# A change to a kernel

A Trainium2 kernel in Tile. Each change is traced through the code before it is run; then its result is given, and at the end why.

## The reference

~~~python
import jax, jax.numpy as jnp
from jax import lax
import numpy as np
D_MODEL = 2048
BATCH = 1
SEQ = 256
DEPTH = 1
FOX_HEADS = 8
FOX_HD = 128
FOX_WIDTH = FOX_HEADS * FOX_HD
Q_BLOCK = 128
MLSTM_HEADS = 4
MLSTM_DQK = 128
MLSTM_DV = 256
MLSTM_QK_WIDTH = MLSTM_HEADS * MLSTM_DQK
MLSTM_V_WIDTH = MLSTM_HEADS * MLSTM_DV
MLSTM_CHUNK = 64
D_FF = 5632
CONV_W = 3
EPS = 1e-6
OFF_FQ = 0
OFF_FK = OFF_FQ + FOX_WIDTH
OFF_FV = OFF_FK + FOX_WIDTH
OFF_FF = OFF_FV + FOX_WIDTH
OFF_MQ = OFF_FF + FOX_HEADS
OFF_MK = OFF_MQ + MLSTM_QK_WIDTH
OFF_MV = OFF_MK + MLSTM_QK_WIDTH
OFF_MO = OFF_MV + MLSTM_V_WIDTH
OFF_MI = OFF_MO + MLSTM_V_WIDTH
OFF_MF = OFF_MI + MLSTM_HEADS
OFF_GA = OFF_MF + MLSTM_HEADS
OFF_GM = OFF_GA + D_MODEL
D_IN = OFF_GM + D_MODEL
kernel_name = "hybrid_fox_mlstm_convffn"
def rmsnorm(x, g):
    x32 = x.astype(jnp.float32)
    y = x32 * lax.rsqrt(jnp.mean(x32 * x32, axis=-1, keepdims=True) + EPS)
    return (y * g.astype(jnp.float32)).astype(x.dtype)
def forgetting_attention(q, k, v, log_f):
    B, S, H, D = q.shape
    F = jnp.cumsum(log_f, axis=1).transpose(0, 2, 1)
    scale = D ** -0.5
    outs = []
    for blk in range(S // Q_BLOCK):
        q0, q1 = blk * Q_BLOCK, (blk + 1) * Q_BLOCK
        qb = q[:, q0:q1].astype(jnp.float32)
        kb = k[:, :q1].astype(jnp.float32)
        vb = v[:, :q1]
        logits = jnp.einsum('bqhd,bkhd->bhqk', qb, kb) * scale
        logits = logits + F[:, :, q0:q1, None] - F[:, :, None, :q1]
        q_pos = q0 + jnp.arange(Q_BLOCK)
        k_pos = jnp.arange(q1)
        causal = k_pos[None, :] <= q_pos[:, None]
        logits = jnp.where(causal, logits, -jnp.inf)
        p = jax.nn.softmax(logits, axis=-1)
        outs.append(jnp.einsum('bhqk,bkhd->bqhd', p.astype(vb.dtype), vb))
    return jnp.concatenate(outs, axis=1)
def mlstm_chunkwise(q, k, v, i_pre, log_f):
    B, S, H, DK = q.shape
    DV = v.shape[-1]
    L = MLSTM_CHUNK
    NC = S // L
    f32 = jnp.float32
    def chunks(a):
        return a.astype(f32).reshape(B, NC, L, H, a.shape[-1]).transpose(1, 0, 3, 2, 4)
    def gchunks(a):
        return a.astype(f32).reshape(B, NC, L, H).transpose(1, 0, 3, 2)
    qc = chunks(q) * (DK ** -0.5)
    kc, vc = chunks(k), chunks(v)
    ic, fc = gchunks(i_pre), gchunks(log_f)
    causal = jnp.tril(jnp.ones((L, L), dtype=bool))
    def step(carry, inp):
        C, n, m = carry
        qt, kt, vt, it, ft = inp
        b = jnp.cumsum(ft, axis=-1)
        dlog = b[..., :, None] - b[..., None, :] + it[..., None, :]
        dlog = jnp.where(causal, dlog, -jnp.inf)
        inter = b + m[..., None]
        m_row = jnp.maximum(inter, dlog.max(axis=-1))
        s = jnp.einsum('bhtd,bhsd->bhts', qt, kt) * jnp.exp(dlog - m_row[..., None])
        inter_w = jnp.exp(inter - m_row)
        num = inter_w[..., None] * jnp.einsum('bhtd,bhde->bhte', qt, C) + jnp.einsum('bhts,bhse->bhte', s, vt)
        den = inter_w * jnp.einsum('bhtd,bhd->bht', qt, n) + s.sum(axis=-1)
        h = num / jnp.maximum(jnp.abs(den), jnp.exp(-m_row))[..., None]
        bL = b[..., -1]
        w_log = bL[..., None] - b + it
        m_new = jnp.maximum(bL + m, w_log.max(axis=-1))
        decay = jnp.exp(bL + m - m_new)
        ws = jnp.exp(w_log - m_new[..., None])
        C_new = decay[..., None, None] * C + jnp.einsum('bhs,bhsd,bhse->bhde', ws, kt, vt)
        n_new = decay[..., None] * n + jnp.einsum('bhs,bhsd->bhd', ws, kt)
        return (C_new, n_new, m_new), h
    init = (jnp.zeros((B, H, DK, DV), f32), jnp.zeros((B, H, DK), f32), jnp.zeros((B, H), f32))
    _, hs = lax.scan(step, init, (qc, kc, vc, ic, fc))
    return hs.transpose(1, 0, 3, 2, 4).reshape(B, S, H, DV).astype(v.dtype)
def causal_dwconv(u, w, b):
    S = u.shape[1]
    up = jnp.pad(u, ((0, 0), (CONV_W - 1, 0), (0, 0)))
    out = b
    for j in range(CONV_W):
        out = out + up[:, j:j + S] * w[j]
    return out
def setup_inputs(seed: int = 0) -> dict:
    key = jax.random.key(seed)
    ks = jax.random.split(key, 20)
    nrm = lambda k, shape, s: jax.random.normal(k, shape, jnp.float32) * s
    L = DEPTH
    return {
        "x": nrm(ks[0], (BATCH, SEQ, D_MODEL), 1.0),
        "norm1_g": 1.0 + nrm(ks[1], (L, D_MODEL), 0.1),
        "w_in": nrm(ks[2], (L, D_MODEL, D_IN), D_MODEL ** -0.5),
        "fox_f_bias": jnp.linspace(1.0, 4.0, FOX_HEADS, dtype=jnp.float32)[None] + nrm(ks[3], (L, FOX_HEADS), 0.1),
        "q_norm_g": 1.0 + nrm(ks[4], (L, FOX_HD), 0.1),
        "k_norm_g": 1.0 + nrm(ks[5], (L, FOX_HD), 0.1),
        "m_i_bias": nrm(ks[6], (L, MLSTM_HEADS), 0.1),
        "m_f_bias": jnp.linspace(3.0, 6.0, MLSTM_HEADS, dtype=jnp.float32)[None] + nrm(ks[7], (L, MLSTM_HEADS), 0.1),
        "m_norm_g": 1.0 + nrm(ks[8], (L, MLSTM_HEADS, MLSTM_DV), 0.1),
        "w_proj_a": nrm(ks[9], (L, FOX_WIDTH, D_MODEL), FOX_WIDTH ** -0.5),
        "w_proj_m": nrm(ks[10], (L, MLSTM_V_WIDTH, D_MODEL), MLSTM_V_WIDTH ** -0.5),
        "w_out": nrm(ks[11], (L, D_MODEL, D_MODEL), D_MODEL ** -0.5),
        "norm2_g": 1.0 + nrm(ks[12], (L, D_MODEL), 0.1),
        "w_up": nrm(ks[13], (L, D_MODEL, 2 * D_FF), D_MODEL ** -0.5),
        "conv_w": nrm(ks[14], (L, CONV_W, 2 * D_FF), CONV_W ** -0.5),
        "conv_b": nrm(ks[15], (L, 2 * D_FF), 0.02),
        "w_down": nrm(ks[16], (L, D_FF, D_MODEL), D_FF ** -0.5),
    }
def reference(x, norm1_g, w_in, fox_f_bias, q_norm_g, k_norm_g, m_i_bias, m_f_bias,
              m_norm_g, w_proj_a, w_proj_m, w_out, norm2_g, w_up, conv_w, conv_b, w_down):
    B, S, _ = x.shape
    for l in range(DEPTH):
        h = rmsnorm(x, norm1_g[l])
        z = jnp.einsum('bsd,de->bse', h, w_in[l])
        fq = rmsnorm(z[..., OFF_FQ:OFF_FK].reshape(B, S, FOX_HEADS, FOX_HD), q_norm_g[l])
        fk = rmsnorm(z[..., OFF_FK:OFF_FV].reshape(B, S, FOX_HEADS, FOX_HD), k_norm_g[l])
        fv = z[..., OFF_FV:OFF_FF].reshape(B, S, FOX_HEADS, FOX_HD)
        f_logf = jax.nn.log_sigmoid((z[..., OFF_FF:OFF_MQ] + fox_f_bias[l]).astype(jnp.float32))
        a_out = forgetting_attention(fq, fk, fv, f_logf).reshape(B, S, FOX_WIDTH)
        mq = z[..., OFF_MQ:OFF_MK].reshape(B, S, MLSTM_HEADS, MLSTM_DQK)
        mk = z[..., OFF_MK:OFF_MV].reshape(B, S, MLSTM_HEADS, MLSTM_DQK)
        mv = z[..., OFF_MV:OFF_MO].reshape(B, S, MLSTM_HEADS, MLSTM_DV)
        m_o = jax.nn.sigmoid(z[..., OFF_MO:OFF_MI]).reshape(B, S, MLSTM_HEADS, MLSTM_DV)
        m_ipre = (z[..., OFF_MI:OFF_MF] + m_i_bias[l]).astype(jnp.float32)
        m_logf = jax.nn.log_sigmoid((z[..., OFF_MF:OFF_GA] + m_f_bias[l]).astype(jnp.float32))
        hm = mlstm_chunkwise(mq, mk, mv, m_ipre, m_logf)
        m_out = (rmsnorm(hm, m_norm_g[l]) * m_o).reshape(B, S, MLSTM_V_WIDTH)
        g_a = jax.nn.sigmoid(z[..., OFF_GA:OFF_GM])
        g_m = jax.nn.sigmoid(z[..., OFF_GM:D_IN])
        merged = (g_a * jnp.einsum('bse,ed->bsd', a_out, w_proj_a[l])
                  + g_m * jnp.einsum('bse,ed->bsd', m_out, w_proj_m[l]))
        x = x + jnp.einsum('bsd,de->bse', merged, w_out[l])
        h2 = rmsnorm(x, norm2_g[l])
        u = causal_dwconv(jnp.einsum('bsd,df->bsf', h2, w_up[l]), conv_w[l], conv_b[l])
        u_gate, u_val = u[..., :D_FF], u[..., D_FF:]
        x = x + jnp.einsum('bsf,fd->bsd', jax.nn.silu(u_gate) * u_val, w_down[l])
    return x
_drawn_inputs = setup_inputs
def setup_inputs(seed=0):
    import zlib
    import numpy as np
    out = dict(_drawn_inputs(seed))
    spreads = {}
    factors = {'q_norm_g': 3.284, 'k_norm_g': 2.945, 'm_i_bias': 200.0, 'conv_b': 4.05}
    for name, (base, spread) in spreads.items():
        noise = np.random.default_rng([zlib.crc32(name.encode()), seed]).standard_normal(out[name].shape)
        drawn = base * np.exp(spread * noise) if base else spread * noise
        out[name] = __import__('jax').numpy.asarray(drawn.astype(out[name].dtype))
    for name, factor in factors.items():
        out[name] = (out[name] * factor).astype(out[name].dtype)
    return out
~~~

## The kernel

This version passes the check below. Parts that the changes do not touch are left out, as marked.

~~~python
from contextlib import ExitStack
import numpy as np
import concourse.bass as bass
import concourse.tile as tile
from concourse import mybir
from concourse._compat import with_exitstack
from concourse.masks import make_causal_mask, make_identity, make_upper_triangular
F32 = mybir.dt.float32
F32R = mybir.dt.float32r
BF16 = mybir.dt.bfloat16
AF = mybir.ActivationFunctionType
ALU = mybir.AluOpType
AX = mybir.AxisListType
P = 128
D = 2048
S = 256
KD = D // P
FH, FD = 8, 128
MH, MDK, MDV = 4, 128, 256
FOXW = FH * FD
MW = MH * MDV
DFF = 5632
NF = DFF // P
EPS = 1e-6
BIG = 1e30
NG = 16
MOG = (348, 346, 346)
# ... lines 28 to 37 stand in the diff
    const = ctx.enter_context(tc.tile_pool(name="const", bufs=1))
    wpool = ctx.enter_context(tc.tile_pool(name="wpool", bufs=3))
    big = ctx.enter_context(tc.tile_pool(name="big", bufs=1))
    work = ctx.enter_context(tc.tile_pool(name="work", bufs=2))
    dram = ctx.enter_context(tc.tile_pool(name="dram", bufs=1, space=bass.MemoryType.DRAM))
    psacc = ctx.enter_context(tc.tile_pool(name="psacc", bufs=4, space=bass.MemoryType.PSUM))
    psaux = ctx.enter_context(tc.tile_pool(name="psaux", bufs=4, space=bass.MemoryType.PSUM))
    def acc_tile(name):
        return psacc.tile([P, 512], F32, tag="acc", name=name)
    def aux_tile(name):
# ... lines 48 to 54 stand in the diff
    def small(name, shape, bufs=4):
        return work.tile(shape, F32, tag=f"s_{name}", bufs=bufs, name=name)
# ... lines 57 to 63 stand in the diff
    for i in range(8):
        add_chunk(a["w_mog0"][i], 2 * (MOG[0] + MOG[1]))
    add_b(a["w_mog1"], MOG[2])
    def add_pairs(ap, patterns):
        for i, kind in enumerate("".join(patterns)):
            pieces = ("b", "b21", "t13", "t24") if kind == "S" else ("whole", "whole")
            add_chunk(ap[i], 2048, pieces)
    for name in ("w_fox", "w_mqk", "w_mv"):
        add_b(a[name], 512)
# ... lines 73 to 88 stand in the diff
        nc.sync.dma_start(raws[i][:, c], src[:, c])
    def split_sub(j):
        if j >= len(subs_of) or j in subs:
            return
        i, s, kind = subs_of[j]
        load_chunk(i)
        if j < KD:
            put(hT[j][:, 0, :], hT[j][:, 1, :], xT[j], cst[:, C_G1 + j : C_G1 + j + 1])
        n = 512 if kind == "b21" else chunks[i][1] // 2
        raw, sums = raws[i], s_tiles.get("sums")
        if kind == "whole":
# ... lines 100 to 108 stand in the diff
                raw[:, :512].unsqueeze(1).to_broadcast([P, 2, 512]),
                src.rearrange("p (i c) -> p i c", i=2), ALU.subtract,
            )
        elif kind == "b21":
            src = raw[:, 1536:]
            nc.vector.tensor_tensor(sums[:, 1024:1536], raw[:, 1024:1536], sums[:, :512], ALU.subtract)
        elif kind == "t13":
            src = sums[:, :1024]
            nc.vector.tensor_tensor(sums[:, 1536:], raw[:, 1536:], sums[:, 1024:1536], ALU.subtract)
        else:
            src = sums[:, 1024:]
        wh = wpool.tile([P, 1024], F32R, tag="wh", bufs=3, name=f"wh{j}")
        wl = wpool.tile([P, 1024], F32R, tag="wl", bufs=3, name=f"wl{j}")
        nc.scalar.activation(wh[:, :n], src, AF.Copy)
        nc.vector.tensor_tensor(wl[:, :n], src, wh[:, :n].bitcast(F32), ALU.subtract)
        subs[j] = (wh[:, :n], wl[:, :n])
    state = {"sub": 0}
    def next_sub(ahead=2):
        j = state["sub"]
        state["sub"] = j + 1
        i = subs_of[j][0]
        for c in range(i, i + 3):
            load_chunk(c)
        for q in range(j, j + ahead):
            split_sub(q)
        return subs.pop(j)
    tasks = []
    def run_tasks(n):
        for _ in range(min(n, len(tasks))):
            tasks.pop(0)()
# ... lines 139 to 145 stand in the diff
                out=lo, in0=src, scalar=scale, in1=hi.bitcast(F32), op0=ALU.mult, op1=ALU.subtract
            )
    def operand(name, n=KD):
        ts = [a8(f"{name}{i}", [4, 2, S], F32R) for i in range((n + 3) // 4)]
        return [ts[k // 4][:, k % 4] for k in range(n)], [
# ... lines 151 to 157 stand in the diff
        sv = scratch("sv", [P, n * P])
        s2, s3, s4 = (sv[:, i * P : (i + 1) * P] for i in range(3))
        s1 = sv[:, 3 * P :] if keep else a21
        nc.vector.tensor_tensor(s3, a21, a11, ALU.subtract)
        nc.vector.tensor_tensor(s1, a21, a22, ALU.add)
        nc.vector.tensor_tensor(s2, s1, a11, ALU.subtract)
        nc.vector.tensor_tensor(s4, a12, s2, ALU.subtract)
        put(dst[0], dst[1], sv)
    def mm(out, lhsT, rhs, start, stop):
        nc.tensor.matmul(out, lhsT, rhs, start=start, stop=stop)
    def product_b(outs, act, k, wh, wl, first, last):
        for tok in range(2):
            t = slice(tok * P, (tok + 1) * P)
            for o, w in zip(outs[tok], wh):
                mm(o, act[k][:, 1, t], w, first, False)
            for o, w in zip(outs[tok], wh):
                mm(o, act[k][:, 0, t], w, False, False)
            for o, w in zip(outs[tok], wl):
                mm(o, act[k][:, 0, t], w, False, last)
    def block_b(name, act, n_k, n, k0=0, per_chunk=1, pool=acc_tile):
        outs = [[pool(f"{name}_{tok}")[:, :n]] for tok in range(2)]
        for k in range(0, n_k, 2):
            wh, wl = next_sub()
            for q in range(2):
                ws = slice(q * n, (q + 1) * n)
# ... lines 183 to 194 left out
    def half_a(z, act, s, tasks_per_sub=1):
        wh, wl = next_sub()
        products_a(z, act, range(8 * s, 8 * s + 8), wh, wl, s == 0, s == 1)
        run_tasks(tasks_per_sub)
    def block_a(name, act, pool=acc_tile):
        z = pool(name)
        for s in range(2):
            half_a(z, act, s)
        return z
    def s_block(name, pairs, s_ops, pattern, pools, dst, add=True, per_piece=0):
        q = [[pools[0](f"{name}q{tok}{h}") for h in range(2)] for tok in range(2)]
        ps, late, left = {}, [], pattern.count("S")
        n_s = left
        def prod(out, x, w, c, first, last):
            wh, wl = w[0][:, c * 512 : (c + 1) * 512], w[1][:, c * 512 : (c + 1) * 512]
            mm(out, x[1], wh, first, False)
            mm(out, x[0], wh, False, False)
            mm(out, x[0], wl, False, last)
        def piece():
            w = next_sub(3)
            for _ in range(min(2, len(late))):
                late.pop(0)()
            run_tasks(per_piece)
            return w
        def tt(o, x, y):
            late.append(lambda: nc.vector.tensor_tensor(o, x, y, ALU.add))
        for m, kind in enumerate(pattern):
            def op(i, tok):
                t = slice(tok * P, (tok + 1) * P)
                return pairs[m][:, i, 0, t], pairs[m][:, i, 1, t]
            if kind == "p":
                last = m == len(pattern) - 1
                ws = [piece(), piece()] if last else []
                todo = (
                    [(i, tok, h) for h in range(2) for tok in range(2) for i in range(2)] if last
                    else [(i, tok, h) for i in range(2) for h in range(2) for tok in range(2)]
                )
                for i, tok, h in todo:
                    if i == len(ws):
                        ws.append(piece())
                    prod(q[tok][h], op(i, tok), ws[i], 1 - h, m == 0 and i == 0, last and i == 1)
# ... lines 236 to 245 stand in the diff
            w = piece()
            prod(ps[5], s1, w, 0, first, last)
            prod(ps[7], s3, w, 1, first, last)
            w = piece()
            prod(ps[6], s2, w, 0, first, last)
            prod(q[1][0], op(1, 1), w, 1, False, False)
            if not last:
                continue
            c11, c12, c21, c22 = (dst(tok, h) for tok in range(2) for h in range(2))
            u2 = scratch("u2", [P, 512])
            if add:
                u3 = scratch("u3", [P, 512])
                late.append(lambda: nc.scalar.activation(u2, ps[1], AF.Copy))
# ... lines 259 to 266 left out
            else:
                late.append(lambda: nc.scalar.activation(c11, ps[1], AF.Copy))
# ... lines 269 to 273 left out
            f()
        return q
    def halves_added(z):
        t = scratch("sum", [P, S], tag="u1k", bufs=5)
        nc.scalar.activation(t, z[:, S:], AF.Copy)
        nc.vector.tensor_tensor(t, t, z[:, :S], ALU.add)
        return t
    cst = const.tile([P, CST], F32, name="cst")
    rows = const.tile([P, NG], F32, name="rows")
# ... lines 283 to 289 stand in the diff
        )
        load_chunk(i, 0)
        load_chunk(i, 1)
    for i in range(4):
        load_first(i)
    warm = scratch("warm", [P, 512]).bitcast(BF16)[:, :512]
    nc.vector.memset(warm, 0.0)
    ps_warm = aux_tile("ps_warm")
    for _ in range(9):
        nc.tensor.matmul(ps_warm, warm[:, :P], warm, start=True, stop=True)
    first = small("first", [P, 1], 1)
    nc.vector.memset(first, 0.0)
    nc.scalar.activation(first, first, AF.Square)
    ident = const.tile([P, P], F32, name="ident")
    make_identity(nc, ident)
    identb = const.tile([P, P], BF16, name="identb")
    make_identity(nc, identb)
    upper = const.tile([P, P], F32, name="upper")
    make_upper_triangular(nc, upper)
    ones = const.tile([P, P], F32, name="ones")
    nc.gpsimd.memset(ones, 1.0)
    mhalf = const.tile([P, 8], F32, name="mhalf")
    nc.gpsimd.memset(mhalf, -0.5)
    mask_qk = const.tile([P, P], BF16, name="mask_qk")
    make_causal_mask(nc, mask_qk, mask_val=-BIG)
    mask_st = const.tile([P, P], BF16, name="mask_st")
# ... lines 316 to 320 left out
    sel = const.tile([3 * 32, FH, P], BF16, name="sel")
# ... lines 322 to 326 left out
        )
    nFT = const.tile([3 * 32, S], BF16, name="nFT")
    MT = const.tile([3 * 32, S], BF16, name="MT")
    nc.gpsimd.memset(MT, 0.0)
    def bf16_parts(parts, rest):
        for i, p in enumerate(parts):
            nc.vector.tensor_copy(p, rest)
            if i < 2:
                nc.vector.tensor_tensor(rest, rest, p, ALU.subtract)
# ... lines 336 to 357 stand in the diff
            nc.vector.tensor_scalar_mul(dg[:, tok * P : (tok + 1) * P], ident, r[:, tok : tok + 1])
        ps = aux_tile("ps_rb")
        mm(ps[:, :S], ones, dg, True, True)
        nc.scalar.activation(rb, ps[:, :S], AF.Copy)
    og = a8("og", [2, MW])
    g16 = const.tile([P, 2, NG], F32, name="g16")
    def gate_evac(z, n, at, c0):
        for tok in range(2):
            r = r1[:, tok : tok + 1]
            if c0:
                nc.vector.scalar_tensor_tensor(
                    out=g16[:, tok, :], in0=z[tok][:, :NG], scalar=r, in1=rows, op0=ALU.mult,
# ... lines 370 to 375 stand in the diff
        for i in range(4, 8) if k == 0 else ():
# ... lines 377 to 386 stand in the diff
    gate_evac(z2, MOG[2], MOG[0] + MOG[1] - NG, 0)
    at4 = const.tile([P, 2, MH], F32, name="at4")
    em = const.tile([P, 2, MH], F32, name="em")
    logf = const.tile([P, 2, 12], F32, name="logf")
    Fs = const.tile([P, 2, 12], F32, name="Fs")
    aT, rowM = small("aT", [MH, S], 1), small("rowM", [MH, S], 1)
    def gates_a():
        x = g16[:, :, :12]
        e, u, l, c = (small(n, [P, 2, 12], 1) for n in ("ge", "gu", "gl", "gc"))
        nc.vector.scalar_tensor_tensor(
            out=c, in0=x, scalar=-1.0, in1=x, op0=ALU.mult, op1=ALU.min
# ... lines 398 to 401 left out
        nc.vector.scalar_tensor_tensor(
            out=c, in0=u, scalar=-1.0, in1=e, op0=ALU.add, op1=ALU.subtract
        )
        nc.vector.reciprocal(u, u)
        nc.vector.tensor_tensor(c, c, u, ALU.mult)
        nc.vector.tensor_tensor(l, l, c, ALU.subtract)
        nc.vector.scalar_tensor_tensor(
            out=logf, in0=x, scalar=0.0, in1=l, op0=ALU.min, op1=ALU.subtract
        )
    def gates_b():
        ps = aux_tile("ps_F")
# ... lines 413 to 425 left out
        for tok in range(2):
# ... lines 427 to 433 left out
        ps = aux_tile("ps_M")
        for tok in range(2):
# ... lines 436 to 442 left out
        nc.scalar.activation(em, m, AF.Exp, scale=-1.0)
# ... lines 444 to 447 left out
    mv = big.tile([P, 2, MH, MDV + 2], F32, tag="mv", name="mv")
    nc.gpsimd.memset(mv[:, :, :, MDV:], 1.0)
    def transpose4(src, name):
        ps = aux_tile(name)
# ... lines 452 to 454 left out
    def qk_evac(z, dst, b, gcol, scale, name):
        for tok in range(2):
            r = r1[:, tok : tok + 1]
            ss, v, c = (small(n, [P, 4]) for n in ("qss", "qv", "qc"))
            for i in range(4):
                junk = junk_tile(P)
                nc.scalar.activation(
                    junk, z[tok][:, i * P : (i + 1) * P], AF.Square, scale=r,
                    accum_out=ss[:, i : i + 1],
                )
            rsqrt_mean(c, ss, FD, v)
            nc.vector.tensor_scalar_mul(c, c, r)
            qn = scratch("qn", [P, 512])
            nc.vector.tensor_tensor(
                qn.rearrange("p (i d) -> p i d", i=4), z[tok].rearrange("p (i d) -> p i d", i=4),
                c.unsqueeze(2).to_broadcast([P, 4, FD]), ALU.mult,
            )
            def finish(tok=tok, qn=qn):
                ps = transpose4(qn, f"ps_{name}{b}{tok}")
                g = cst[:, gcol : gcol + 1]
                out = dst[:, 4 * b : 4 * b + 4, tok * P : (tok + 1) * P]
                nc.vector.tensor_scalar(out, ps, g, scale, ALU.mult, ALU.mult)
            tasks.append(finish)
    for b in range(2):
        qk_evac(block_b(f"fq{b}", hT, KD, 512), qT, b, C_QG, FD**-0.5, "q")
    for b in range(2):
# ... lines 481 to 513 stand in the diff
        for tok in range(2):
            nc.scalar.activation(
                fv[:, tok, b * 512 : (b + 1) * 512], z[tok], AF.Copy, scale=r1[:, tok : tok + 1]
            )
    am, _ = operand("am")
    live = {}
    def fox0(h):
        ps = aux_tile(f"ps_s{h}")
        for q0, n, o in ((0, P, 0), (P, S, P)):
            out = ps[:, o : o + n]
            mm(out, qT[:, h, q0 : q0 + P], kT[:, h, :n], True, False)
            mm(out, sel[:, h, :], nFT[:, :n], False, False)
            mm(ps[:, o + q0 : o + q0 + P], identb, mask_qk, False, True)
        live["s", h] = ps
    def fox1(h):
        ps = live.pop(("s", h))
        p = scratch("p", [P, 512])
        nm, sm = small("nm", [P, 2]), small("sm", [P, 2])
        for i, sl in enumerate((slice(0, P), slice(P, P + S))):
            nc.vector.tensor_reduce(nm[:, i : i + 1], ps[:, sl], AX.X, ALU.max, negate=True)
            nc.scalar.activation(
                p[:, sl], ps[:, sl], AF.Exp, bias=nm[:, i : i + 1], accum_out=sm[:, i : i + 1]
            )
        nc.vector.reciprocal(sm, sm)
# ... lines 538 to 542 left out
        ps = aux_tile(f"ps_t{h}")
# ... lines 544 to 552 left out
        ps = aux_tile(f"ps_o{h}")
# ... lines 554 to 563 left out
    for dst, scale, name in ((mqT, MDK**-0.5, "mq"), (mkT, 1.0, "mk")):
# ... lines 565 to 571 left out
        for tok in range(2):
# ... lines 573 to 577 left out
        ps, pm = aux_tile(f"ps_ks{h}"), aux_tile(f"ps_km{h}")
# ... lines 579 to 584 left out
        ps, pm = live.pop(("ks", h))
# ... lines 586 to 600 left out
    def ml3(h):
        out = live.pop(("n", h))
        dn, ss, v, c = (small(n, [P, 2]) for n in ("dn", "nss", "nv", "nc"))
        mo = scratch("mo", [P, 512])
        for tok in range(2):
# ... lines 606 to 613 left out
        for tok in range(2):
            t = slice(tok, tok + 1)
            junk = junk_tile(MDV)
# ... lines 617 to 621 left out
        for tok in range(2):
# ... lines 623 to 630 left out
        ps = aux_tile(f"ps_mt{h}")
        for tok in range(2):
# ... lines 633 to 641 left out
    tasks.extend([lambda m=m: gate_sums(m) for m in g_sums])
    gates = []
    for b in range(4):
        gt = a8(f"gate{b}", [2, 1024])
        pools = (acc_tile, aux_tile) if b % 2 == 0 else (aux_tile, acc_tile)
        dst = lambda tok, h, gt=gt: gt[:, tok, h * 512 : (h + 1) * 512]
# ... lines 648 to 661 left out
    def merged_pair(m, ms):
        ps = (aux_tile if m < 6 else acc_tile)(f"ps_m{m}")
# ... lines 664 to 673 left out
        nc.scalar.activation(v, ps, AF.Copy)
        t = wo_tile[:, wo_sums.index(m)]
        put_sums(v, (t[:, 0], t[:, 1]), False)
        put_pair(mT_pairs[m], v)
# ... lines 678 to 680 left out
    for b in range(4):
        if b % 2 == 0:
            mg = a8(f"mg{b}", [2, 2, 512])
        ms = [mg[:, b % 2, tok] for tok in range(2)]
        c = slice(b % 2 * 512, (b % 2 + 1) * 512)
        for g in range(2):
            z = block_b(f"p{g}{b}", am, 8, 512, k0=8 * g)
            for tok in range(2):
                gt = gates[2 * g + b // 2][:, tok, c]
                if g == 0:
                    nc.vector.tensor_tensor(ms[tok], z[tok], gt, ALU.mult)
                else:
                    t = scratch("mt", [P, 512])
                    nc.vector.tensor_tensor(t, z[tok], gt, ALU.mult)
                    nc.vector.tensor_tensor(ms[tok], ms[tok], t, ALU.add)
        tasks.extend([lambda m=m, ms=ms: merged_pair(m, ms) for m in (2 * b, 2 * b + 1)])
    x2 = [a8(f"x2{tok}", [D]) for tok in range(2)]
# ... lines 698 to 716 stand in the diff
        if b == 1:
            late_tasks = list(tasks)
            tasks.clear()
        q = s_block(f"wo{b}", mT_pairs, wo_ops, WO_PAIRS, pools, dst, True, 1 - b)
        if b == 1:
            for f in late_tasks:
                f()
        for h in range(2):
# ... lines 725 to 804 stand in the diff
                nc.vector.tensor_tensor(v, v, q[tok][h], ALU.add)
                c = c0 + h * 512
                nc.sync.dma_start(a["out"][tok * P : (tok + 1) * P, c : c + 512], v)
def _blocks(w, n, kt=4):
    k, cols = w.shape
    w = w.reshape(k // (kt * P), kt, P, cols // n, n).transpose(3, 0, 2, 1, 4)
    return np.ascontiguousarray(w).reshape(-1, P, kt * n)
def _pairs(w):
    k, n = w.shape
    w = w.reshape(k // (2 * P), 2, P, n // 1024, 2, 512)[:, :, :, :, ::-1]
    return np.ascontiguousarray(w.transpose(3, 0, 2, 1, 4, 5)).reshape(-1, P, 2048)
def _layout(i):
    w_in = np.asarray(i["w_in"])[0]
    o = np.cumsum([0, FOXW, FOXW, FOXW, FH, MH * MDK, MH * MDK, MW, MW, MH, MH, D, D])
    part = [w_in[:, o[n] : o[n + 1]] for n in range(12)]
    fq, fk, fv, ff, mq, mk, mv, mo, mi, mf, ga, gm = part
    mog = np.concatenate([ff, mf, mi, mo], axis=1)
# ... lines 822 to 833 stand in the diff
    )
    rows = np.concatenate(
        [np.asarray(i[n]).reshape(1, -1) for n in ("fox_f_bias", "m_f_bias", "m_i_bias")],
        axis=1,
    )
    return {
        "x": x,
        "xT": x.reshape(S, KD, P).transpose(2, 1, 0),
        "cst": cst,
        "rows": rows,
        "w_mog0": _blocks(mog[:, : MOG[0] + MOG[1]], MOG[0] + MOG[1], kt=2),
        "w_mog1": _blocks(mog[:, MOG[0] + MOG[1] :], MOG[2]),
        "w_fox": _blocks(np.concatenate([fq, fk, fv], axis=1), 512),
        "w_mqk": _blocks(np.concatenate([mq, mk], axis=1), P, kt=KD),
        "w_mv": _blocks(mv, 512),
# ... lines 849 to 856 stand in the diff
    from concourse.bass_utils import run_bass_kernel_spmd
    nc = bacc.Bacc("TRN2", target_bir_lowering=False, num_devices=1)
    arrays, aps = {}, {}
    for name, v in _layout(inputs).items():
        v = np.ascontiguousarray(v)
        arrays[f"in_{name}"] = v
        aps[name] = nc.dram_tensor(
            f"in_{name}", v.shape, mybir.dt.from_np(v.dtype), kind="ExternalInput"
        ).ap()
    aps["out"] = nc.dram_tensor("out_y", (S, D), F32, kind="ExternalOutput").ap()
# ... lines 867 to 869 left out
    return np.ascontiguousarray(r.results[0]["out_y"]).reshape(1, S, D)
~~~

## The check

Each version is built for the chip and then run in the instruction-level simulator with its race detector on. The run must end, and the outputs must be finite and agree with the reference within bounds. A version can fail by a data race, a semaphore race, a deadlock, NaN or inf, wrong values, a read of memory that it has not written, or a refusal by the build. The simulator fills memory that was never written with NaN and refuses most reads of bytes that still belong to an earlier tile. Tile gives a tile its slot at its first write; tiles of one tag take their slots in the order in which the code first writes them, while other ready work may be reordered; a deadlock over slots is found when the kernel is built.

## Change 1, to the kernel above

~~~diff
--- before.py
+++ after.py
@@ -28,10 +28,20 @@
 PLAIN = "p" * 8
 G_PAIRS = "pSpSpSpp"
 WO_PAIRS = "pSpSpppp"
+UP_PAIRS = "ppSpSppp"
 Y_PAIRS = "ppp" + "Sp" * 7 + "S" + "pppp"
 N_S = Y_PAIRS.count("S")
+N_OUT = 6
+Y_ORDER = list(range(N_OUT, NF // 2)) + list(range(N_OUT))
+Y_KIND = {m: Y_PAIRS[i] for i, m in enumerate(Y_ORDER)}
+W2K = 4
 C_G1, C_G2, C_QG, C_KG, C_MG, C_CONV = 0, 16, 32, 33, 34, 42
 CST = C_CONV + 2 * NF * 4
+class Lazy:
+    def __init__(self, f):
+        self.f = f
+    def __getitem__(self, i):
+        return self.f(i)
 @with_exitstack
 def trunk(ctx: ExitStack, tc: tile.TileContext, a):
     nc = tc.nc
@@ -48,7 +58,7 @@
         return psaux.tile([P, 512], F32, tag="aux", name=name)
     def a8(name, shape, dtype=F32):
         return big.tile([P, *shape], dtype, tag="a8", bufs=15, name=name)
-    def scratch(name, shape, tag="w2k", bufs=4):
+    def scratch(name, shape, tag="w2k", bufs=W2K):
         return work.tile(shape, F32, tag=tag, bufs=bufs, name=name)
     def junk_tile(n):
         return work.tile([P, 512], BF16, tag="junk", bufs=1, name="junk")[:, :n]
@@ -57,7 +67,7 @@
     chunks, subs_of = [], []
     def add_chunk(ap, n, pieces=("whole", "whole")):
         subs_of.extend((len(chunks), i, kind) for i, kind in enumerate(pieces))
-        chunks.append((ap, n, ap.tensor.name))
+        chunks.append((ap, n))
     def add_b(ap, n):
         for i in range(ap.shape[0]):
             add_chunk(ap[i], 4 * n)
@@ -73,16 +83,14 @@
     add_pairs(a["w_g"], [PLAIN] + [G_PAIRS] * 3)
     add_b(a["w_p"], 512)
     add_pairs(a["w_out"], [WO_PAIRS] * 2)
-    n = len(subs_of)
-    add_b(a["w_up"], 512)
-    subs_of[n + 1], subs_of[n + 2] = subs_of[n + 2], subs_of[n + 1]
+    add_pairs(a["w_up"], [UP_PAIRS] * (NF // 4))
     add_pairs(a["w_dn"], [Y_PAIRS] * 2)
-    raws, subs, s_tiles = {}, {}, {"of": None}
+    raws, subs, s_tiles = {}, {}, {}
     n_chunk = len(chunks)
     def load_chunk(i, part=None):
         if i >= n_chunk or (i in raws and part != 1):
             return
-        src, n, _ = chunks[i]
+        src, n = chunks[i]
         if i not in raws:
             raws[i] = wpool.tile([P, 2048], F32, tag="raw", bufs=3, name=f"raw{i}")
         c = slice(0, n) if part is None else slice(part * n // 2, (part + 1) * n // 2)
@@ -100,9 +108,8 @@
             src = raw[:, s * n : (s + 1) * n]
         elif kind == "b":
             src = raw[:, 512:1536]
-            if s_tiles["of"] != chunks[i][2]:
-                s_tiles["of"] = chunks[i][2]
-                s_tiles["sums"] = a8(f"sums{i}", [2048])
+            if not s_tiles:
+                s_tiles["sums"] = a8("sums", [2048])
             sums = s_tiles["sums"]
             nc.vector.tensor_tensor(
                 sums[:, :1024].rearrange("p (i c) -> p i c", i=2),
@@ -139,7 +146,7 @@
     def put(hi, lo, src, scale=None):
         if scale is None:
             nc.scalar.activation(hi, src, AF.Copy)
-            nc.vector.tensor_tensor(lo, src, hi.bitcast(F32), ALU.subtract)
+            return nc.vector.tensor_tensor(lo, src, hi.bitcast(F32), ALU.subtract)
         else:
             nc.scalar.activation(hi, src, AF.Copy, scale=scale)
             nc.vector.scalar_tensor_tensor(
@@ -151,7 +158,7 @@
             ts[m // 2][:, 2 * (m % 2) : 2 * (m % 2) + 2] for m in range(n // 2)
         ]
     def put_pair(pair, src):
-        put(pair[:, :, 0, :], pair[:, :, 1, :], src.rearrange("p (k s) -> p k s", k=2))
+        return put(pair[:, :, 0, :], pair[:, :, 1, :], src.rearrange("p (k s) -> p k s", k=2))
     def put_sums(src, dst, keep):
         a11, a21, a12, a22 = (src[:, i * P : (i + 1) * P] for i in range(4))
         n = 4 if keep else 3
@@ -236,10 +243,10 @@
                 continue
             first, last = left == n_s, left == 1
             left -= 1
+            s1, s2, s3, s4 = s_ops[m]
+            w = piece()
             if first:
                 ps = {i: pools[1](f"{name}p{i}") for i in (1, 5, 7, 6)}
-            s1, s2, s3, s4 = s_ops[m]
-            w = piece()
             prod(ps[1], op(0, 0), w, 0, first, last)
             prod(q[0][1], s4, w, 1, False, False)
             prod(q[0][0], op(1, 0), piece(), 0, False, False)
@@ -283,7 +290,7 @@
     nc.scalar.dma_start(cst[:, :C_CONV], a["cst"][:, :C_CONV])
     xts = [a8(f"xT{i}", [8, S]) for i in range(2)]
     xT = [xts[k // 8][:, k % 8] for k in range(KD)]
-    hT, _ = operand("hT")
+    hT, hT_pairs = operand("hT")
     def load_first(i):
         nc.sync.dma_start(
             xts[i // 4][:, 2 * (i % 4) : 2 * (i % 4) + 2, :], a["xT"][:, 2 * i : 2 * i + 2, :]
@@ -336,22 +343,14 @@
     def rsqrt_mean(out, ss, n, tmp):
         nc.vector.tensor_scalar(tmp, ss, 1.0 / n, EPS, ALU.mult, ALU.add)
         nc.gpsimd.tensor_tensor(out, tmp, mhalf[:, : out.shape[1]], ALU.pow)
-    sq = const.tile([P, S], F32, name="sq")
     rb = const.tile([P, S], F32, name="rb")
     r1, r2 = const.tile([P, 2], F32, name="r1"), const.tile([P, 2], F32, name="r2")
-    def add_square(x, first):
-        if first:
-            nc.scalar.activation(sq, x, AF.Square)
-            return
-        t = scratch("t2", [P, S], tag="u1k", bufs=5)
-        nc.scalar.activation(t, x, AF.Square)
-        nc.gpsimd.tensor_tensor(sq, sq, t, ALU.add)
-    def norm(r):
-        ps = aux_tile("ps_norm")
-        for tok in range(2):
-            mm(ps[:, tok : tok + 1], sq[:, tok * P : (tok + 1) * P], ones[:, :1], True, True)
-        v = small("v", [P, 2], 1)
-        rsqrt_mean(r, ps[:, :2], D, v)
+    def add_squares(ss, x):
+        nc.scalar.activation(junk_tile(512), x, AF.Square, accum_out=ss)
+    def norm(r, ss, n):
+        t, v = small("ss", [P, 2], 1), small("v", [P, 2], 1)
+        nc.vector.tensor_reduce(t, ss, AX.X, ALU.add)
+        rsqrt_mean(r, t, n, v)
     def as_rows(r):
         dg = scratch("dg", [P, S], tag="u1k", bufs=5)
         for tok in range(2):
@@ -370,6 +369,8 @@
                     op1=ALU.add,
                 )
             nc.scalar.activation(og[:, tok, at : at + n - c0], z[tok][:, c0:n], AF.Sigmoid, scale=r)
+    xt = [a8(f"xt{tok}", [D]) for tok in range(2)]
+    ss1 = const.tile([P, 2, 4], F32, name="ss1")
     z = [[acc_tile(f"mog{c}_{tok}")[:, :n] for c, n in enumerate(MOG[:2])] for tok in range(2)]
     for k in range(KD):
         wh, wl = next_sub()
@@ -377,10 +378,15 @@
             load_first(i)
         cols = [slice(0, MOG[0]), slice(MOG[0], MOG[0] + MOG[1])]
         product_b(z, hT, k, [wh[:, c] for c in cols], [wl[:, c] for c in cols], k == 0, k == KD - 1)
-        add_square(xT[k], k == 0)
+        if k == 2:
+            for tok in range(2):
+                nc.gpsimd.dma_start(xt[tok], a["x"][tok * P : (tok + 1) * P, :])
+        if k >= KD // 2:
+            tok, q = divmod(k - KD // 2, 4)
+            add_squares(ss1[:, tok, q : q + 1], xt[tok][:, q * 512 : (q + 1) * 512])
     nc.gpsimd.dma_start(rows, a["rows"].partition_broadcast(P))
     nc.gpsimd.dma_start(cst[:, C_CONV:], a["cst"][:, C_CONV:])
-    tasks.extend([lambda: norm(r1), lambda: as_rows(r1)])
+    tasks.extend([lambda: norm(r1, ss1, D), lambda: as_rows(r1)])
     z2 = block_b("mog2", hT, KD, MOG[2], pool=aux_tile)
     gate_evac([x[0] for x in z], MOG[0], 0, NG)
     gate_evac([x[1] for x in z], MOG[1], MOG[0] - NG, 0)
@@ -481,33 +487,26 @@
         qk_evac(block_b(f"fk{b}", hT, KD, 512), kT, b, C_KG, 1.0, "k")
     _, hN_pairs = operand("hN")
     g_sums = [m for m, kind in enumerate(G_PAIRS) if kind == "S"]
-    g_ops, hv = {}, {}
-    def load_x(m):
-        if m < KD // 2:
-            hv[m] = scratch("hv", [P, 2, S])
-            nc.gpsimd.dma_start(hv[m], a["xT"][:, 2 * m : 2 * m + 2, :])
+    g_ops = {}
+    def whole(pair):
+        v = scratch("gv", [P, 2, S])
+        nc.vector.tensor_tensor(
+            v, pair[:, :, 0, :].bitcast(F32), pair[:, :, 1, :].bitcast(F32), ALU.add
+        )
+        return v
     def normalised(m):
-        load_x(m + 1)
-        v = hv.pop(m)
-        for i in range(2):
-            c = C_G1 + 2 * m + i
-            nc.vector.scalar_tensor_tensor(
-                out=v[:, i, :], in0=v[:, i, :], scalar=cst[:, c : c + 1], in1=rb, op0=ALU.mult,
-                op1=ALU.mult,
-            )
+        v = whole(hT_pairs[m])
+        nc.vector.tensor_tensor(v, v, rb.unsqueeze(1).to_broadcast([P, 2, S]), ALU.mult)
         put_pair(hN_pairs[m], v.rearrange("p k s -> p (k s)"))
     def gate_sums(m):
         i = g_sums.index(m)
         if i % 2 == 0:
             g_ops["tile"] = a8(f"gs{i}", [2, 2, 512], F32R)
-        t, v = g_ops["tile"][:, i % 2], scratch("gv", [P, 2, S])
-        hi, lo = (hN_pairs[m][:, :, l, :].bitcast(F32) for l in range(2))
-        nc.vector.tensor_tensor(v, hi, lo, ALU.add)
+        t, v = g_ops["tile"][:, i % 2], whole(hN_pairs[m])
         put_sums(v.rearrange("p k s -> p (k s)"), (t[:, 0], t[:, 1]), True)
         g_ops[m] = [
             (t[:, 0, c * P : (c + 1) * P], t[:, 1, c * P : (c + 1) * P]) for c in (3, 0, 1, 2)
         ]
-    tasks.append(lambda: load_x(0))
     tasks.extend([lambda m=m: normalised(m) for m in range(KD // 2)])
     for b in range(2):
         z = block_b(f"fv{b}", hT, KD, 512)
@@ -698,19 +697,46 @@
     xs = dram.tile([P, 2, D], F32, name="xs")
     for tok in range(2):
         nc.gpsimd.dma_start(x2[tok], a["x"][tok * P : (tok + 1) * P, :])
-    h2, _ = operand("h2")
+    _, h2_pairs = operand("h2")
     ss2 = const.tile([P, 2, 4], F32, name="ss2")
-    def transposed(k):
-        ps = (aux_tile if k < KD // 2 else acc_tile)(f"ps_h{k}")
+    up_sums = [m for m, kind in enumerate(UP_PAIRS) if kind == "S"]
+    up_tile = big.tile([P, len(up_sums), 2, 3 * P], F32R, tag="mv", name="us")
+    up_ops = {}
+    rs, rho = const.tile([P, 2], F32, name="rs"), const.tile([P, 2], F32, name="rho")
+    xn = {}
+    def scaled(b):
+        xn[b] = a8(f"xn{b}", [2, 1024])
+        for h in range(2):
+            for tok in range(2):
+                c = slice(b * 1024 + h * 512, b * 1024 + (h + 1) * 512)
+                nc.scalar.activation(
+                    xn[b][:, tok, h * 512 : (h + 1) * 512], x2[tok][:, c], AF.Copy,
+                    scale=rs[:, tok : tok + 1],
+                )
+    def transposed(m):
+        b = m // 4
+        ps = (aux_tile if b == 0 else acc_tile)(f"ps_h{m}")
         for i in range(2):
+            c = (2 * m + i) % 8 * P
             for tok in range(2):
                 nc.tensor.transpose(
-                    ps[:, i * S + tok * P : i * S + (tok + 1) * P],
-                    x2[tok][:, (k + i) * P : (k + i + 1) * P], ident,
+                    ps[:, i * S + tok * P : i * S + (tok + 1) * P], xn[b][:, tok, c : c + P], ident
                 )
+        g2 = [cst[:, C_G2 + 2 * m + i : C_G2 + 2 * m + i + 1] for i in range(2)]
+        if m not in up_sums:
+            for i in range(2):
+                put(h2_pairs[m][:, i, 0], h2_pairs[m][:, i, 1], ps[:, i * S : (i + 1) * S], g2[i])
+            return
+        v = scratch("hv", [P, 512])
         for i in range(2):
-            c = C_G2 + k + i
-            put(h2[k + i][:, 0, :], h2[k + i][:, 1, :], ps[:, i * S : (i + 1) * S], cst[:, c : c + 1])
+            t = slice(i * S, (i + 1) * S)
+            nc.scalar.activation(v[:, t], ps[:, t], AF.Copy, scale=g2[i])
+        t = up_tile[:, up_sums.index(m)]
+        put_sums(v, (t[:, 0], t[:, 1]), False)
+        put_pair(h2_pairs[m], v)
+        up_ops[m] = [(h2_pairs[m][:, 0, 0, P:], h2_pairs[m][:, 0, 1, P:])] + [
+            (t[:, 0, c * P : (c + 1) * P], t[:, 1, c * P : (c + 1) * P]) for c in range(3)
+        ]
     for b in range(2):
         pools = (aux_tile, acc_tile) if b == 0 else (acc_tile, aux_tile)
         dst = lambda tok, h, b=b: x2[tok][:, b * 1024 + h * 512 : b * 1024 + (h + 1) * 512]
@@ -725,80 +751,118 @@
             for tok in range(2):
                 v = dst(tok, h)
                 nc.vector.tensor_tensor(v, v, q[tok][h], ALU.add)
-                junk = junk_tile(512)
-                c = 2 * b + h
-                nc.scalar.activation(junk, v, AF.Square, accum_out=ss2[:, tok, c : c + 1])
+                add_squares(ss2[:, tok, 2 * b + h : 2 * b + h + 1], v)
+        if b == 0:
+            norm(rs, ss2[:, :, :2], D // 2)
+        scaled(b)
         for tok in range(2):
             c = slice(b * 1024, (b + 1) * 1024)
             nc.gpsimd.dma_start(xs[:, tok, c], x2[tok][:, c])
-        tasks.extend([lambda k=k: transposed(k) for k in range(8 * b, 8 * b + 8, 2)])
+        tasks.extend([lambda m=m: transposed(m) for m in range(4 * b, 4 * b + 4)])
     def norm2():
-        ss, v = small("ss", [P, 2], 1), small("v", [P, 2], 1)
-        nc.vector.tensor_reduce(ss, ss2, AX.X, ALU.add)
-        rsqrt_mean(r2, ss, D, v)
-    g_tiles, g_pairs = operand("ghl", NF)
+        t = small("rinv", [P, 2], 1)
+        norm(r2, ss2, D)
+        nc.vector.reciprocal(t, rs)
+        nc.vector.tensor_tensor(rho, r2, t, ALU.mult)
     s_dram = dram.tile([P, N_S * 6 * P], F32R, name="s_dram")
-    ubuf = [const.tile([P, S + 2], F32, name=f"u{i}") for i in range(3)]
-    for u in ubuf:
-        nc.gpsimd.memset(u[:, :2], 0.0)
-    def up_evac(f, z):
-        u = ubuf[f % 3]
-        t = halves_added(z)
-        nc.vector.tensor_tensor(u[:, 2:], t, rb, ALU.mult)
-        w = [cst[:, C_CONV + 4 * f + i : C_CONV + 4 * f + i + 1] for i in range(4)]
-        t = scratch("t", [P, S], tag="u1k", bufs=5)
-        nc.scalar.activation(t, u[:, 2:], AF.Identity, scale=w[2], bias=w[3])
-        for i in (1, 0):
-            nc.vector.scalar_tensor_tensor(
-                out=t, in0=u[:, i : i + S], scalar=w[i], in1=t, op0=ALU.mult, op1=ALU.add
-            )
-        return t
-    ups = [aux_tile(f"up{i}") for i in range(2)]
-    half_a(ups[0], h2, 0, 2)
-    tasks.extend([norm2, lambda: as_rows(r2)])
-    half_a(ups[1], h2, 0, 2)
-    half_a(ups[0], h2, 1)
-    half_a(ups[1], h2, 1)
-    n_s = 0
-    for j in range(NF):
+    g_dram = dram.tile([P, N_OUT, 4 * S], F32R, name="g_dram")
+    g_pairs, us, gvs = {}, {}, {}
+    def as_columns(j, c):
+        ps, at = (aux_tile if j // 4 % 2 == 0 else acc_tile)(f"ps_u{j}"), j % 4 * P
+        for h in range(2):
+            for tok in range(2):
+                nc.tensor.transpose(
+                    ps[:, h * S + tok * P : h * S + (tok + 1) * P],
+                    c[:, tok, h * 512 + at : h * 512 + at + P], ident,
+                )
+        us[j] = work.tile([P, 2, S], F32, tag="u2k", bufs=2, name=f"u{j}")
+        nc.scalar.activation(us[j].rearrange("p h s -> p (h s)"), ps, AF.Copy)
+    def convolved(j):
+        u, out = us.pop(j), []
         for i in range(2):
-            z = ups[i] if j == 0 else block_a(f"up{2 * j + i}", h2, aux_tile)
-            t = up_evac(2 * j + i, z)
-            if i == 0:
-                sg = scratch("sg", [P, S], tag="u1k", bufs=5)
-                nc.scalar.activation(sg, t, AF.Silu)
+            f = 2 * j + i
+            w = [cst[:, C_CONV + 4 * f + q : C_CONV + 4 * f + q + 1] for q in range(4)]
+            t = scratch("t", [P, S], tag="u1k", bufs=5)
+            nc.scalar.activation(t, u[:, i, :], AF.Identity, scale=w[2], bias=w[3])
+            for q in (1, 0):
+                d = 2 - q
+                nc.vector.scalar_tensor_tensor(
+                    out=t[:, d:], in0=u[:, i, : S - d], scalar=w[q], in1=t[:, d:], op0=ALU.mult,
+                    op1=ALU.add,
+                )
+            out.append(t)
+        sg = scratch("sg", [P, S], tag="u1k", bufs=5)
+        nc.scalar.activation(sg, out[0], AF.Silu)
+        m = j // 2
         if j % 2 == 0:
-            gv = scratch("gv", [P, 512])
-        nc.vector.tensor_tensor(gv[:, (j % 2) * S : (j % 2 + 1) * S], sg, t, ALU.mult)
+            gvs[m] = scratch("gv", [P, 512])
+        gv = gvs[m]
+        nc.vector.tensor_tensor(gv[:, (j % 2) * S : (j % 2 + 1) * S], sg, out[1], ALU.mult)
         if j % 2 == 0:
-            continue
-        m = j // 2
-        if Y_PAIRS[m] == "S":
-            se = big.tile([P, 2, 3 * P], F32R, tag="mv", name=f"se{m}")
-            put_sums(gv, (se[:, 0], se[:, 1]), False)
+            return
+        if m % 2 == 0:
+            gvs["tile"] = a8(f"ghl{m}", [4, 2, S], F32R)
+        g_pairs[m] = gvs["tile"][:, 2 * (m % 2) : 2 * (m % 2) + 2]
+        if Y_KIND[m] == "S":
+            n = [q for q in Y_ORDER if Y_KIND[q] == "S"].index(m) * 6 * P
+            se = [work.tile([P, 3 * P], F32R, tag="w2k", bufs=W2K, name=f"se{m}_{l}") for l in range(2)]
+            put_sums(gv, se, False)
+            for l in range(2):
+                nc.gpsimd.dma_start(s_dram[:, n + l * 3 * P : n + (l + 1) * 3 * P], se[l])
+        put_pair(g_pairs[m], gv)
+        if m < N_OUT:
             nc.gpsimd.dma_start(
-                s_dram[:, n_s * 6 * P : (n_s + 1) * 6 * P], se.rearrange("p l c -> p (l c)")
-            )
-            n_s += 1
-        put_pair(g_pairs[m], gv)
+                g_dram[:, m], g_pairs[m].rearrange("p k l s -> p (k l s)")
+            )
+    nop = [lambda: None]
+    first_tasks = list(tasks)
+    tasks.clear()
+    tasks.extend(nop * 4 + first_tasks + [norm2])
+    for b in range(NF // 4):
+        pools = (aux_tile, acc_tile) if b % 2 == 0 else (acc_tile, aux_tile)
+        c = a8(f"c{b}", [2, 1024])
+        dst = lambda tok, h, c=c: c[:, tok, h * 512 : (h + 1) * 512]
+        q = s_block(f"up{b}", h2_pairs, up_ops, UP_PAIRS, pools, dst, False, 2)
+        run_tasks(len(tasks))
+        for h in range(2):
+            for tok in range(2):
+                v = dst(tok, h)
+                nc.vector.tensor_tensor(v, v, q[tok][h], ALU.add)
+                nc.scalar.activation(v, v, AF.Copy, scale=rho[:, tok : tok + 1])
+        ts, es = [
+            [lambda j=j, f=f, c=c: f(j, c) if c is not None else f(j) for j in range(4 * b, 4 * b + 4)]
+            for f, c in ((as_columns, c), (convolved, None))
+        ]
+        tasks.extend(nop * 4 + [ts[0]] + nop + [ts[1], es[0], ts[2], ts[3]] + nop + [es[1]])
+        tasks.extend(nop + [es[2]] + nop + [es[3]])
+    for m in range(N_OUT):
+        if m % 2 == 0:
+            t = a8(f"gback{m}", [2, 4 * S], F32R)
+        nc.gpsimd.dma_start(t[:, m % 2], g_dram[:, m])
+        g_pairs[m] = t[:, m % 2].rearrange("p (k l s) -> p k l s", k=2, l=2)
     blocks = []
-    for i in range(N_S * 6 // 16):
+    def load_sums(i):
         t = a8(f"s_ops{i}", [16 * P], F32R)
         nc.gpsimd.dma_start(t, s_dram[:, i * 16 * P : (i + 1) * 16 * P])
-        blocks += [t[:, q * P : (q + 1) * P] for q in range(16)]
-    y_ops = {}
-    for i, m in enumerate(m for m, kind in enumerate(Y_PAIRS) if kind == "S"):
-        g = g_pairs[m]
-        y_ops[m] = [(g[:, 0, 0, P:], g[:, 0, 1, P:])] + [
-            (blocks[6 * i + c], blocks[6 * i + 3 + c]) for c in range(3)
+        blocks.extend(t[:, q * P : (q + 1) * P] for q in range(16))
+    n_sums = N_S * 6 // 16
+    for i in range(n_sums - 1):
+        load_sums(i)
+    tasks.append(lambda: load_sums(n_sums - 1))
+    s_pos = [pos for pos, kind in enumerate(Y_PAIRS) if kind == "S"]
+    def sums_of(pos):
+        g, i = g_pairs[Y_ORDER[pos]], 6 * s_pos.index(pos)
+        return [(g[:, 0, 0, P:], g[:, 0, 1, P:])] + [
+            (blocks[i + c], blocks[i + 3 + c]) for c in range(3)
         ]
+    y_pairs, y_ops = Lazy(lambda pos: g_pairs[Y_ORDER[pos]]), Lazy(sums_of)
     for b in range(2):
         pools = (acc_tile, aux_tile) if b == 0 else (aux_tile, acc_tile)
         xr = big.tile([P, 2, 1024], F32, tag="mv", name=f"xr{b}")
         c0 = b * 1024
         nc.gpsimd.dma_start(xr, xs[:, :, c0 : c0 + 1024])
         dst = lambda tok, h, xr=xr: xr[:, tok, h * 512 : (h + 1) * 512]
-        q = s_block(f"y{b}", g_pairs, y_ops, Y_PAIRS, pools, dst)
+        q = s_block(f"y{b}", y_pairs, y_ops, Y_PAIRS, pools, dst, True, 2)
         for h in range(2):
             for tok in range(2):
                 v = dst(tok, h)
@@ -822,12 +886,12 @@
     x = np.asarray(i["x"])[0]
     kp = lambda v: np.asarray(v).reshape(-1, P).T
     w_up = np.asarray(i["w_up"])[0]
-    halves = lambda w: np.stack(
-        [w[..., :DFF].reshape(*w.shape[:-1], NF, P), w[..., DFF:].reshape(*w.shape[:-1], NF, P)],
-        axis=-2,
-    ).reshape(*w.shape[:-1], 2 * DFF)
+    w_dn = np.asarray(i["w_down"])[0].reshape(NF // 2, 2 * P, D)[Y_ORDER].reshape(DFF, D)
+    def halves(w, n):
+        w = w.reshape(*w.shape[:-1], 2, DFF // n, n).swapaxes(-3, -2)
+        return w.reshape(*w.shape[:-3], 2 * DFF)
     conv = np.concatenate([np.asarray(i["conv_w"])[0], np.asarray(i["conv_b"])], axis=0)
-    conv = halves(conv).reshape(4, 2 * NF, P).transpose(2, 1, 0).reshape(P, -1)
+    conv = halves(conv, P).reshape(4, 2 * NF, P).transpose(2, 1, 0).reshape(P, -1)
     cst = np.concatenate(
         [kp(i["norm1_g"]), kp(i["norm2_g"]), kp(i["q_norm_g"]), kp(i["k_norm_g"]),
          kp(i["m_norm_g"]), conv], axis=1
@@ -849,8 +913,8 @@
         "w_g": _pairs(np.concatenate([ga, gm], axis=1)),
         "w_p": _blocks(np.concatenate([i["w_proj_a"][0], i["w_proj_m"][0]], axis=0), 512),
         "w_out": _pairs(np.asarray(i["w_out"])[0]),
-        "w_up": _blocks(halves(w_up), P, kt=KD),
-        "w_dn": _pairs(np.asarray(i["w_down"])[0]),
+        "w_up": _pairs(halves(w_up, 512)),
+        "w_dn": _pairs(w_dn),
     }
 def kernel(**inputs):
     import concourse.bacc as bacc
~~~

### Trace

1. Hunks in order.
   - Constants: `UP_PAIRS`, `Y_ORDER`, `Y_KIND`, `Lazy`; `put` returns a value.
   - Weights: `w_up` moves to `add_pairs`. One `sums` tile (tag a8) serves all S chunks.
   - `s_block`: `piece()` now runs before the `ps` tiles are named.
   - Norm 1: `sq`/`add_square` are replaced by token-major `xt` (2 a8 tiles), `ss1` and accum_out.
   - `normalised` rebuilds x·g from `hT_pairs` instead of a DMA.
   - Norm 2: split into `rs`, `xn`, `rho`; `up_tile` uses tag mv.
   - Up: `c{b}` (a8), `ps_u`, `u2k` (2 slots), `se` (w2k), `g_dram`, `gback`, `s_ops`.
   - Down: lazy operands. Host layout of `w_up`, `w_dn` changes.

2. Norm 1. At k=8..11 `divmod(k - 8, 4)` gives tok 0, q 0..3; at k=15 it gives tok 1, q 3. All eight columns of `ss1` are written before the `norm(r1, ss1, D)` task. Partition is token, as `r1[:, tok]` expects. `xt` is loaded at k==2, before its first reader at k=8.

3. `normalised`: `hT` is hi + lo of x·g1, through `put` with scale `cst[:, C_G1 + j]`. Times `rb` this equals the old product. `hT` is still read by the later `fv` blocks, so the tiles are alive.

4. Does the half-width norm change values? `rs` comes from `ss2[:, :, :2]` over D//2, after both h of b=0. `xn = x2*rs`, h2 = xnᵀ·g2, then `scale=rho` with rho = r2/rs. The product is x2·r2·g2·W, as in the reference. `norm2` is the ninth task of up0, after the four nops and `transposed(4..7)`, so it runs in piece 5. `rho` is first read after the block.

5. Are the up operands ready? Tasks for m=0..3 are held as `late_tasks` during wo1 and run after it. In up0, nops fill pieces 1 and 2, m=4,5 run in piece 3 and m=6,7 in piece 4. `up_ops[2]` exists before up0 and `up_ops[4]` before pattern position 4. All are written before use in code order.

6. PSUM slots. Even up blocks take q from aux and ps from acc. `ps_u` of an even block uses aux while the next block has q in acc and ps in aux. The old q tiles are evacuated before the tasks. The list is nop×4, ts0, nop, ts1, es0, ts2, ts3, nop, es1, nop, es2, nop, es3. Two per piece puts ts3 (index 9) in piece 5. The first S starts at piece 5 (p and p take four), so all four `ps_u` are named before the four ps tiles. In y0 the S at position 3 is piece 7; block 10's `ps_u` are aux, then ps aux. The order holds there too.

7. `u2k` has two slots, and u0, u1, u2, u3 are written in the order ts0, ts1, [es0], ts2, ts3, [es1]. ts3's copy needs u1's slot, which only es1 releases, later in the code. Is that a cycle? es1 reads u1 and writes u1k, gv, sv, se and a ghl tile; none depends on u3 or on the later ps tiles. Other ready work may be reordered past the blocked copy, so es1 proceeds and frees u1. The `ps_u3` bank simply waits. No cycle.

8. es3 ends in piece 8, and u2 is taken after the last S (pieces 11 to 14). Four fit in four; sv is released by the lo subtraction and gv by `put_pair`, neither needing a fifth slot.

9. a8 has 15 slots. In up10: sums 1, h2 4, c9 and c10 2, ghl for b=3..9 7, in all 14; ghl0, 2, 4 are released by their `g_dram` DMAs. Before y0, after h2 ends: sums 1, c10 1, ghl 7, gback 3, s_ops 2, in all 14. ghl20 in es1 makes 15. `load_sums(2)` is the task after es3, and c10's readers, ts0..ts3, come earlier, so its slot is free: 15 again. The count is exact but in the right order. In the w_p phase sums now stays held: am 4, gates 4, sums 1, mg, growing mT; gates 0 and 2 leave after b=1. The wo_tile line is not printed; a sixteenth tile is not shown.

10. Spill indices. S positions are 3, 5, …, 15, 17, mapping to m = 9, 11, …, 21, 1. The writer's n is the rank of m in `Y_ORDER`; the reader's is `s_pos.index(pos)`: equal. `s_ops1` covers blocks 16..31, whose last writer is m=19 (rank 5, blocks 30..35) in up10, before the load. Rank 6 (m=21) is written in es3 before `load_sums(2)`, which runs in piece 9. Rank 5 is first read at position 13, long after. `g_pairs[20]` exists before position 14. DRAM dependencies are through tiles that Tile tracks.

11. Host layout. `halves(w_up, 512)` gives gate 512 then value 512 per 1024 block, matching `c[:, tok, h*512 + at]`. `halves(conv, P)` gives f = 2j+i. `w_dn` is permuted by `Y_ORDER` in 256-row groups, as the y operands are. Convolution: t[:, d:] += u[:, :S-d]·w[2-d], which is zero padding.

12. Tag mv: mv 8256 bytes, up_tile 2·2·384·4 = 6144, xr 8192, used in turn; xr0 waits for up10. Space: +4096 (u2k), −1024 (sq), −3·1032 (ubuf), that is −24, plus about 56 bytes of small tiles. Growth is close to nothing.

13. Operand rules: transposes take SBUF fp32 to PSUM; `put` from PSUM has one PSUM input; GpSimd pow works on SBUF only. The f32r DMAs go out on the GpSimd queue, where the Trainium skill's DMA page allows casts.

14. The riskiest new access is the write of u3 before u1 is released, together with a8 filled to exactly 15. The first is closed by es1's independence, the second by `tasks.append(lambda: load_sums(n_sums - 1))` following the `c` readers. A pass is forecast, a slot deadlock being the remaining doubt.

Verdict before the run: it passes the check (chance of passing: 82 in 100).

### Result

The version passed the check. It also gave the right result on a Trainium2 chip.

## Why change 1 passed

A near version produced NaN or inf:

~~~text
NonfiniteError: s_dram_5514 has 98304 nan elements, 37.5%
~~~

From that version to this one:

~~~diff
--- before.py
+++ after.py
@@ -842,8 +842,12 @@
         g_pairs[m] = t[:, m % 2].rearrange("p (k l s) -> p k l s", k=2, l=2)
     blocks = []
-    for i in range(N_S * 6 // 16):
+    def load_sums(i):
         t = a8(f"s_ops{i}", [16 * P], F32R)
         nc.gpsimd.dma_start(t, s_dram[:, i * 16 * P : (i + 1) * 16 * P])
-        blocks += [t[:, q * P : (q + 1) * P] for q in range(16)]
+        blocks.extend(t[:, q * P : (q + 1) * P] for q in range(16))
+    n_sums = N_S * 6 // 16
+    for i in range(n_sums - 1):
+        load_sums(i)
+    tasks.append(lambda: load_sums(n_sums - 1))
     s_pos = [pos for pos, kind in enumerate(Y_PAIRS) if kind == "S"]
     def sums_of(pos):
~~~

The change evacuates each up block into its `c` tile inline, but puts the transposes, the convolution and the writing of the sums in deferred tasks. Blocks 0 to 9 run theirs inside the next block, but block 10's are still queued when the s_ops loads are written out. Position 15 of `Y_PAIRS` is m = 21; its sums have rank 6 and fill blocks 36 to 41 of `s_dram`. They are written only in es3 (j = 43), in piece 8 of `y0`.

The near version loaded all three s_ops tiles at once, before `y0`. Its third load read blocks 32 to 47, 16 × 128 = 2048 columns, while 6 × 128 = 768 of them were unwritten. 768 × 128 partitions = 98304 elements, and 768/2048 = 37.5%: exactly the message. Ranks 5 and 7 (m = 19 and m = 1) were already written.

Here `tasks.append(lambda: load_sums(n_sums - 1))` makes that load the 17th task, behind es3, the 16th. It runs in piece 9, and `Lazy` delays the lookup until position 13 first needs those blocks.

The rule is Tile's and the check's: dependencies follow traced accesses in code order, so a read written before its writer does not wait for it, and in the simulator never-written memory holds NaN. What the near version does on a chip is not shown.

The trace in hindsight. Step 10 decided it: "Rank 6 (m=21) is written in es3 before `load_sums(2)`, which runs in piece 9" recounts correctly and is the ordering that the near version broke.

Step 7 is false in saying that es1 "writes u1k, gv, sv, se and a ghl tile". es1 finishes m = 2b, and the S pairs are m = 9, 11, 13, 15, 17, 19, 21 and 1, all odd, so it writes neither sv nor se. The conclusion stands.

Step 14 credits the deferred load only with the a8 slots; its proven work is the write-before-read order.

The pass settles the slot-deadlock doubt of steps 7 and 9. Step 9's w_p count rested on the unprinted `wo_tile` line.

To carry over. When a change moves writes into deferred tasks, find which tasks are still queued when the last loop ends, and check that every DRAM load of their results is written in the code after them.
